# A change to a kernel

A Trainium2 kernel in Tile. Each change is traced through the code before it is run; then its result is given, and at the end why.

## The inputs

From the reference program:

~~~python
D_MODEL = 1024
BATCH = 1
SEQ = 1024
DEPTH = 1
SSM_WIDTH = D_MODEL // 2
SSM_GROUP_CH = 16
SSM_GROUPS = SSM_WIDTH // SSM_GROUP_CH
SSM_STATE = 64
SGU_WIDTH = D_MODEL // 2
SGU_HEADS = 8
SGU_HEAD_DIM = SGU_WIDTH // SGU_HEADS
SGU_CHUNK = 128
IN_WIDTH = SSM_WIDTH + 2 * SGU_WIDTH
N_GROUPS = 4
EXPERTS_PER_GROUP = 8
N_EXPERTS = N_GROUPS * EXPERTS_PER_GROUP
TOP_K = 2
D_FF_EXPERT = D_MODEL // 2
EXPERT_BLOCK = 128
RMS_EPS = 1e-6
LN_EPS = 1e-5
kernel_name = "hybrid_s5_sgu_hmoe_block"
_first_inputs = setup_inputs
_narrow_inputs = setup_inputs
~~~

## The kernel

This version passes the check below. Parts that the changes do not touch are left out, as marked.

~~~python
import math
from contextlib import ExitStack
import concourse.bass as bass
import concourse.tile as tile
from concourse import mybir
from concourse._compat import with_exitstack
from concourse.masks import make_identity
F32 = mybir.dt.float32
F32R = mybir.dt.float32r
BF16 = mybir.dt.bfloat16
I32 = mybir.dt.int32
U32 = mybir.dt.uint32
AF = mybir.ActivationFunctionType
OP = mybir.AluOpType
AX = mybir.AxisListType
PSUM = bass.MemoryType.PSUM
DRAM = bass.MemoryType.DRAM
P = 128
NT = 1024
DM = 1024
KD = DM // P
NJ = 8
CH = 128
NPAIR = 16
NSTATE = 64
HCH = 16
GB = 8
NBLK = 4
# ... lines 29 to 35 left out
NW2 = 4
NPART = 3
NONE = 4 * NT
TWO_PI = 2.0 * math.pi
ROUND = 12582912.0
@with_exitstack
def hybrid_block(ctx: ExitStack, tc: tile.TileContext, ins, out, dbg=None):
    nc = tc.nc
    V, A, G, T = nc.vector, nc.scalar, nc.gpsimd, nc.tensor
# ... lines 45 to 52 left out
    def k16(nm, shape, dt=F32):
        return pool.tile([P] + shape, dt, name=name(nm), tag="k16", bufs=N16)
    def k4(nm, shape, dt=F32):
        return pool.tile([P] + shape, dt, name=name(nm), tag="k4", bufs=N4)
    def const(nm, shape, dt=F32):
        return pool.tile(shape, dt, name=nm, tag=nm, bufs=1)
    def tmp(nm, shape, dt=F32, bufs=2):
        return pool.tile(shape, dt, name=name(nm), tag=nm, bufs=bufs)
    def ps_mm():
        return psum.tile([P, 512], F32, name=name("mm"), tag="mm", bufs=4)
    def ps_aux():
        return psum.tile([P, 512], F32, name=name("aux"), tag="aux", bufs=4)
    def tt(o, a, b, op, eng=V):
        eng.tensor_tensor(out=o, in0=a, in1=b, op=op)
    def stt(o, a, s, b, op0, op1, **kw):
        V.scalar_tensor_tensor(out=o, in0=a, scalar=s, in1=b, op0=op0, op1=op1, **kw)
    def ts(o, a, s1, s2=None, op0=OP.mult, op1=None, eng=V):
        if op1 is None:
            eng.tensor_scalar(out=o, in0=a, scalar1=s1, scalar2=None, op0=op0)
        else:
            eng.tensor_scalar(out=o, in0=a, scalar1=s1, scalar2=s2, op0=op0, op1=op1)
    def show(nm, ap):
        if dbg and nm in dbg:
            nc.sync.dma_start(out=dbg[nm], in_=ap)
    def act_copy(o, a):
        A.activation(out=o, in_=a, func=AF.Copy)
    def split(raw, hi, lo):
        A.activation(out=hi, in_=raw, func=AF.Copy)
        tt(lo, raw, hi.bitcast(F32), OP.subtract)
    def mm3(ps, lh, ll, rh, rl, first, last):
        T.matmul(out=ps, lhsT=lh, rhs=rh, start=first, stop=False)
        T.matmul(out=ps, lhsT=lh, rhs=rl, start=False, stop=False)
        T.matmul(out=ps, lhsT=ll, rhs=rh, start=False, stop=last)
# ... lines 86 to 89 left out
        V.tensor_scalar(out=yi, in0=a.bitcast(I32), scalar1=1, scalar2=None, op0=OP.arith_shift_right)
        V.tensor_scalar(out=yi, in0=yi, scalar1=-1.0, scalar2=float(0x5F3759DF), op0=OP.mult, op1=OP.add)
# ... lines 92 to 99 left out
    class Weight:
# ... lines 101 to 103 left out
        def load(self):
            if self.raw is None:
                self.raw = k4("wraw", self.shape)
                for view, src in self.sources:
                    nc.sync.dma_start(out=view(self.raw), in_=src)
        def split(self):
            if self.parts is None:
                self.load()
                if self.make:
                    self.parts = self.make()
                else:
                    self.parts = k4("wh", self.shape, F32R), k4("wl", self.shape, F32R)
                split(self.raw, *self.parts)
# ... lines 117 to 120 left out
    def cols(src, k0, nk, n0, n, make=None):
# ... lines 122 to 125 left out
    side = []
    starts = {}
    def pump():
        for g in list(side):
            if next(g, StopIteration) is StopIteration:
                side.remove(g)
    def run_units(n_load, n_split):
        late = None
        for i, (weights, pe, evac, ahead) in enumerate(units):
            for u in units[i:i + n_load + 1]:
                for w in u[0]:
                    w.load()
            if late:
                late()
            for u in units[i:i + n_split + 1]:
                for w in u[0]:
                    w.split()
            if ahead:
                ahead()
            side.extend(starts.pop(i, []))
            pump()
            pe()
            late = evac
        if late:
            late()
# ... lines 151 to 166 stand in the diff
    for nm, src, n in (("c", ins["c"][0], 8), ("g1", ins["norm1_g"][0], 8), ("b1", ins["b_ada"][0, 0:2 * DM], 16),
                       ("bg", ins["b_gate"][0], 16), ("bglu", ins["b_glu"][0], 4), ("lng", ins["sgu_ln_g"][0], 4),
                       ("dsk", ins["ssm_d"][0].rearrange("g h -> (g h)"), 4)):
        nc.scalar.dma_start(out=vrow[at:at + n, :], in_=src.rearrange("(k p) -> k p", p=P))
# ... lines 171 to 185 stand in the diff
        wa[b] = k16("wada", [KD, 2, 256])
        for s in range(2):
            n0 = s * DM + b * 256
# ... lines 189 to 194 stand in the diff
    V.tensor_copy(out=vcol[:, 0:nrow], in_=vps[:, 0:nrow])
    def col(nm, i=0, n=1):
        return vcol[:, rows[nm][0] + i:rows[nm][0] + i + n]
    csig = const("csig", [P, 8])
# ... lines 199 to 279 stand in the diff
        n = 1
        for s in shape:
            n *= s
        def view(t):
            t = t[:, :n]
            if len(shape) == 2:
                return t.rearrange("p (a b) -> p a b", a=shape[0])
            if len(shape) == 3:
                return t.rearrange("p (a b c) -> p a b c", a=shape[0], b=shape[1])
            return t
        u, w = view(u), view(w)
        tt(u, a_im, b_im, OP.mult, eng)
        tt(w, a_re, b_im, OP.mult, eng)
        tt(o_re, a_re, b_re, OP.mult, eng)
        tt(o_im, a_im, b_re, OP.mult, eng)
        tt(o_re, o_re, u, OP.add if conj_b else OP.subtract, eng)
# ... lines 296 to 377 stand in the diff
        tt(u, a_im, b_im, OP.mult, eng)
        tt(w, a_re, b_im, OP.mult, eng)
        tt(o_re, a_re, b_re, OP.mult, eng)
        tt(o_im, a_im, b_re, OP.mult, eng)
        tt(o_re, o_re, u, OP.subtract, eng)
        tt(o_im, o_im, w, OP.add, eng)
    tabs = {}
# ... lines 385 to 390 stand in the diff
              rv_re[:, r4, :, None].to_broadcast(S4), rv_im[:, r4, :, None].to_broadcast(S4),
              fb_re[:, r4, None, :].to_broadcast(S4), fb_im[:, r4, None, :].to_broadcast(S4), V)
        wre = tb[:, 2048:2560].rearrange("p (r i h) -> p r i h", r=4, i=8)
        wni = tb[:, 2560:3072].rearrange("p (r i h) -> p r i h", r=4, i=8)
        cmul4(wre, wni, pw_re[:, r4, 1:9, None].to_broadcast(S4), pw_im[:, r4, 1:9, None].to_broadcast(S4),
              ct_re[:, r4, None, :].to_broadcast(S4), ct_im[:, r4, None, :].to_broadcast(S4), G)
        ts(wni, wni, -1.0, None, eng=G)
        rre = tb[:, 3072:3584].rearrange("p (r a b) -> p r a b", r=4, a=8)
        rim = tb[:, 3584:4096].rearrange("p (r a b) -> p r a b", r=4, a=8)
        cmul4(rre, rim, rh_re[:, r4, :, None].to_broadcast(S4), rh_im[:, r4, :, None].to_broadcast(S4),
              rl_re[:, r4, None, :].to_broadcast(S4), rl_im[:, r4, None, :].to_broadcast(S4), G)
        yield
        ps = [ps_aux(), ps_aux()]
# ... lines 404 to 416 left out
        kpf = tmp("w2", [P, 512], bufs=NW2)[:, 0:240]
        kp = kpf.rearrange("p (q h) -> p q h", h=HCH)
        V.memset(kp[:, 8:15, :], 0.0)
        V.tensor_copy(out=kp[:, 0:8, :], in_=kps[:, 0:P].rearrange("p (j h) -> p j h", j=8))
        stt(kp[:, 7, :], mask16, col("dsk", b), kp[:, 7, :], OP.mult, OP.add)
        yield
        ps = [ps_aux(), ps_aux()]
        for i in range(8):
            T.transpose(ps[i // 4][:, i % 4 * P:(i % 4 + 1) * P], kpf[:, (7 - i) * HCH:(7 - i) * HCH + P], ident)
        yield
        tv = tb[:, 1024:2048].rearrange("p (g i h) -> p g i h", g=GB, i=8)
        for hf in range(2):
            act_copy(tv[:, :, hf * 4:hf * 4 + 4, :], ps[hf].rearrange("p (i g h) -> p g i h", i=4, g=GB))
# ... lines 430 to 443 stand in the diff
        for j in range(4 * h, 4 * h + 4):
            ts(xt[j], xt[j], rs1[:, j:j + 1], None)
        for k in range(KD):
            ps = ps_aux()
            for i in range(4):
                T.transpose(ps[:, i * P:(i + 1) * P], xt[4 * h + i][:, k * P:(k + 1) * P], ident)
            o = xht[k][:, h * 512:(h + 1) * 512]
            if k % 2:
# ... lines 452 to 462 stand in the diff
            za.extend(k4("za", [GB, 8, HCH]) for _ in range(NBLK))
        for b in range(NBLK):
            V.tensor_copy(out=za[b][:, :, j, :], in_=ps[:, b * P:(b + 1) * P].rearrange("p (g h) -> p g h", g=GB))
# ... lines 466 to 506 stand in the diff
    def za_unit(j):
        def pe():
            za_ps[j] = ps_mm()
            for k in range(KD):
                za_mm(za_ps[j], j, k)
        unit([], pe, lambda: za_read(j, za_ps[j]))
    for j in range(NA, NJ):
        za_unit(j)
    yt = {}
    def ssm(b):
        tb = tabs[b]
        ps = [ps_aux(), ps_aux()]
# ... lines 519 to 522 left out
        for hf in range(2):
# ... lines 524 to 526 left out
        for w in range(2):
            for g in range(GB):
                t_, r = g % 2, g // 2
                T.matmul(out=sps[w][64 * t_:64 * t_ + 64, r * P:(r + 1) * P],
                         lhsT=tb[:, w * 512 + g * 64:w * 512 + (g + 1) * 64], rhs=ut[:, g, :],
                         start=True, stop=True, tile_position=(0, 64 * t_))
        yield
        rre, rim = tb[:, 3072:3584], tb[:, 3584:4096]
        gr = k4("gr", [2, 512])
        t1_ = tmp("w2", [P, 512], bufs=NW2)
        t2_ = tmp("w2", [P, 512], bufs=NW2)
        tt(gr[:, 0], sps[0], rre, OP.mult)
        tt(t1_, sps[1], rim, OP.mult)
        tt(gr[:, 1], sps[1], rre, OP.mult)
        tt(t2_, sps[0], rim, OP.mult)
        tt(gr[:, 0], gr[:, 0], t1_, OP.subtract)
        tt(gr[:, 1], gr[:, 1], t2_, OP.add)
# ... lines 544 to 550 stand in the diff
        G.memset(hs[:, :, :, 0:1], 0.0)
        def s4(ap):
            return ap.rearrange("p (r c) -> p r c", r=4)[:, :, 0:P - 1]
        u1 = tmp("w2", [P, 512], bufs=NW2)
        u2 = tmp("w2", [P, 512], bufs=NW2)
        ho_re, ho_im = hs[:, 0, :, 1:P], hs[:, 1, :, 1:P]
        tt(s4(u1), s4(gr[:, 1]), s4(rim), OP.mult, G)
        tt(ho_re, s4(gr[:, 0]), s4(rre), OP.mult, G)
        tt(ho_re, ho_re, s4(u1), OP.add, G)
        tt(s4(u2), s4(gr[:, 0]), s4(rim), OP.mult, G)
        tt(ho_im, s4(gr[:, 1]), s4(rre), OP.mult, G)
        tt(ho_im, ho_im, s4(u2), OP.subtract, G)
        yield
        yield
        ps = [ps_aux(), ps_aux()]
        for t_ in range(2):
            sl = slice(64 * t_, 64 * t_ + 64)
# ... lines 568 to 576 left out
        for t_ in range(2):
# ... lines 578 to 584 left out
        for hf in range(2):
# ... lines 586 to 589 left out
    def gate_units(d, s):
        w = cols(wgate, 0, KD, s * DM + d * P, P)
        box = {}
        def half(hf):
            sl = slice(hf * 512, (hf + 1) * 512)
            def pe():
                box[hf] = ps_mm()
                for k in range(KD):
                    mm3(box[hf], w.hi(k), w.lo(k), xh(k, sl), xl(k, sl), k == 0, k == KD - 1)
            def evac():
                if hf == 0:
                    box["g"] = k4("gate", [NT])
                A.activation(out=box["g"][:, sl], in_=box[hf], func=AF.Sigmoid, bias=col("bg", 8 * s + d))
                if hf == 1:
                    nc.gpsimd.dma_start(out=gdram[s][d], in_=box["g"])
            unit([w], pe, evac)
        half(0)
        half(1)
    first_gate = len(units)
# ... lines 609 to 613 left out
    def sgu_tables():
        wsr = k4("wsr", [8, P])
        nc.sync.dma_start(out=wsr, in_=ins["sgu_w"][0].rearrange("h t s -> t h s"))
        lnb = k4("lnb", [512])
        nc.sync.dma_start(out=lnb, in_=ins["sgu_ln_b"][0].rearrange("(o n) -> o n", o=1).to_broadcast([P, 512]))
        for t_ in range(2):
            nc.sync.dma_start(out=bias2[64 * t_:64 * t_ + 64],
                              in_=ins["sgu_b"][0].rearrange("(a t) s -> t a s", t=2)[t_:t_ + 1].to_broadcast([64, 4, P]))
        yield
        G.affine_select(out=wsr, in_=wsr, pattern=[[0, 8], [-1, P]], compare_op=OP.is_ge, fill=0.0, base=0, channel_multiplier=1)
        yield
        ps = [ps_aux(), ps_aux()]
        for h in range(8):
            T.transpose(ps[h // 4][:, h % 4 * P:(h % 4 + 1) * P], wsr[:, h, :], ident)
        yield
        wst = sg["wst"] = k4("wst", [8, P])
        for hf in range(2):
            act_copy(wst[:, hf * 4:hf * 4 + 4].rearrange("p h t -> p (h t)"), ps[hf])
        yield
        ps = ps_aux()
        for ct in range(4):
            for t_ in range(2):
                h = 2 * ct + t_
                T.matmul(out=ps[64 * t_:64 * t_ + 64, ct * P:(ct + 1) * P], lhsT=lnb[:, h * 64:(h + 1) * 64],
                         rhs=wst[:, h, :], start=True, stop=True, tile_position=(0, 64 * t_))
        yield
        tt(bias2, bias2, ps.rearrange("p (a t) -> p a t", a=4), OP.add)
    def sgu_mix(m, zps):
        sl = slice(m * P, (m + 1) * P)
        if m == 0:
            sg["mixed"] = k16("mixed", [4, NT])
        mixed = sg["mixed"]
        zv = tmp("w2", [P, 512], bufs=NW2)
        A.activation(out=zv, in_=zps, func=AF.Gelu_apprx_tanh)
        st = tmp("bst", [P, 6])
        V.bn_stats(out=st, in_=zv)
        mv = tmp("bmv", [P, 2])
        V.bn_aggr(out=mv, in_=st)
        rs = tmp("rsv", [P, 1])
# ... lines 653 to 658 stand in the diff
            for t_ in range(2):
                h = 2 * ct + t_
                T.matmul(out=mx[64 * t_:64 * t_ + 64, ct * P:(ct + 1) * P], lhsT=zv[:, h * 64:(h + 1) * 64],
                         rhs=sg["wst"][:, h, :], start=True, stop=True, tile_position=(0, 64 * t_))
        yield
        for ct in range(4):
            stt(mixed[:, ct, sl], mx[:, ct * P:(ct + 1) * P], col("lng", ct), bias2[:, ct], OP.mult, OP.add)
    wv = [cols(w_in, 2 * q, 2, 1024, 512) for q in range(4)]
    def zv_unit(m):
        sl = slice(m * P, (m + 1) * P)
        box = {}
        def pe():
            box[0] = ps_mm()
            for k in range(KD):
# ... lines 673 to 678 left out
    first_zv = len(units)
# ... lines 680 to 682 left out
    def zu_units(ct):
        w = cols(w_in, 0, KD, 512 + ct * P, P)
        def half(hf):
            sl = slice(hf * 512, (hf + 1) * 512)
            box = {}
            def pe():
                box[0] = ps_mm()
                for k in range(KD):
                    mm3(box[0], w.hi(k), w.lo(k), xh(k, sl), xl(k, sl), k == 0, k == KD - 1)
            def evac():
                if hf == 0:
                    ybh.append(k4("ybh", [NT], F32R))
                    ybl.append(k4("ybl", [NT], F32R))
                ug = tmp("w2", [P, 512], bufs=NW2)
                A.activation(out=ug, in_=box[0], func=AF.Gelu_apprx_tanh)
                tt(ug, ug, sg["mixed"][:, ct, sl], OP.mult)
                split(ug, ybh[ct][:, sl], ybl[ct][:, sl])
            unit([w], pe, evac)
        half(0)
        half(1)
    first_zu = len(units)
    for ct in range(4):
        zu_units(ct)
    ytp = {}
    def yt_split():
        ytp["h"] = k16("yth", [4, NT], F32R)
        for b in range(NBLK):
            ytp[b] = k4("ytl", [NT], F32R)
            split(yt[b], ytp["h"][:, b], ytp[b])
            yield
    wglu = [cols(ins["w_glu"][0], 2 * q, 2, 0, 512) for q in range(2)]
    yap = []
    def glu_unit(ct, hf):
        sl = slice(hf * 512, (hf + 1) * 512)
        cw = slice(ct * P, (ct + 1) * P)
# ... lines 718 to 734 left out
    for ct in range(4):
        for hf in range(2):
# ... lines 737 to 748 left out
    def branch_units(d):
# ... lines 750 to 756 left out
        def pe(s, hf):
            sl = slice(hf * 512, (hf + 1) * 512)
# ... lines 759 to 763 left out
        def evac(s, hf):
            if not mg:
                mg.extend(k16("mg", [KD, 512]) for _ in range(2))
            sl = slice(hf * 512, (hf + 1) * 512)
# ... lines 768 to 796 left out
    def mod_rows(which):
        for i in which:
# ... lines 799 to 820 left out
            pss = [ps_aux(), ps_aux()]
            for q in range(4):
                T.matmul(out=pss[q // 2][:, q % 2 * 256:(q % 2 + 1) * 256], lhsT=ident[:, 32 * q:32 * q + 1].to_broadcast([P, P]),
                         rhs=m[:, 0:256], start=True, stop=True)
            if i == 4:
                n2 = bcast_row(ins["norm2_g"][0], "n2g")
            yield
            for h in range(2):
                act_copy(o[:, h * 512:(h + 1) * 512], pss[h])
            if i == 4:
                stt(o, o, 1.0, n2, OP.add, OP.mult)
    def bcast_row(src, nm):
        t = k4(nm, [DM])
# ... lines 834 to 865 stand in the diff
        t = k4("h", [DM])
        nc.sync.dma_start(out=t, in_=x[j * P:(j + 1) * P, :])
        hres.append(t)
    def small(nm, n=1, dt=F32):
        return tmp("r_" + nm, [P, n], dt)
    def first_max(vals, n, nm):
        m = small(nm + "m")
        V.tensor_reduce(out=m, in_=vals, axis=AX.X, op=OP.max)
        e = small(nm + "e", 8)[:, :n]
        ts(e, vals, m, None, OP.is_equal)
        stt(e, e, -8.0, iota8[:, :n], OP.mult, OP.add)
        ix = small(nm + "i")
        V.tensor_reduce(out=ix, in_=e, axis=AX.X, op=OP.min)
# ... lines 879 to 881 left out
    def route(j):
        sl = slice(j * P, (j + 1) * P)
        h = hres[j]
        xn2 = k4("xn2", [DM])
        sq = tmp("sq", [P, 1])
        A.activation(out=xn2, in_=h, func=AF.Square, accum_out=sq)
# ... lines 888 to 898 left out
        for hf in range(2):
# ... lines 900 to 911 left out
        A.activation(out=ex4, in_=L[:, 0:4], func=AF.Exp, bias=ngm, accum_out=gs)
# ... lines 913 to 915 left out
        V.tensor_reduce(out=s8, in_=pr_.rearrange("p g e -> p e g"), axis=AX.X, op=OP.add)
# ... lines 917 to 920 left out
        ex = small("ex")
        tt(ex, m2, m1, OP.subtract)
        A.activation(out=ex, in_=ex, func=AF.Exp)
# ... lines 924 to 929 left out
        V.reciprocal(out=pg, in_=gs)
        dn = small("dn")
        ts(dn, ex, 1.0, None, OP.add)
        V.reciprocal(out=dn, in_=dn)
        rv = tmp("r_rv", [P, 2, 2], I32)
        V.tensor_copy(out=rv[:, :, 0], in_=rowid[:, j])
# ... lines 936 to 940 left out
        T.matmul(out=pps_[:, 0:NEXP], lhsT=before, rhs=mb, start=True, stop=False)
        T.matmul(out=pps_[:, 0:NEXP], lhsT=ones, rhs=cum, start=False, stop=True)
# ... lines 943 to 989 left out
    wx = {}
    for j in range(2, NJ):
        for n in range(2):
            unit([], lambda j=j, n=n: out_mm(j, n, range(KD)), lambda j=j, n=n: out_read(j, n),
# ... lines 994 to 1006 stand in the diff
    cps_ = ps_aux()
    T.matmul(out=cps_[:, 0:NEXP], lhsT=ones, rhs=cum, start=True, stop=True)
    thr = const("thr", [P, 7])
    ts(thr, iota[:, 0:7], float(P), float(P), OP.mult, OP.add)
    over = const("over", [P, NEXP, 7])
    cnt = const("cnt", [P, NEXP])
    def overflow():
        V.tensor_copy(out=cnt, in_=cps_[:, 0:NEXP])
        tt(over, cnt[:, :, None].to_broadcast([P, NEXP, 7]), thr[:, None, :].to_broadcast([P, NEXP, 7]), OP.is_gt)
        V.tensor_reduce(out=cnt, in_=over, axis=AX.X, op=OP.add)
        ts(nxi[:, 0:NEXP], cnt, 1.0, None, OP.add)
        V.tensor_reduce(out=anyo, in_=cnt, axis=AX.X, op=OP.max)
        ts(nxi[:, NEXP:NEXP + 1], anyo, 1.0, float(NEXP), OP.min, OP.mult)
# ... lines 1020 to 1024 left out
    V.tensor_copy(out=yidx, in_=tb_[:, :, 0])
# ... lines 1026 to 1042 left out
        G.indirect_dma_start(out=xg, out_offset=None, in_=xrows[:, :],
                             in_offset=bass.IndirectOffsetOnAxis(ap=xi, axis=0),
                             bounds_check=NT - 1, oob_is_err=False)
# ... lines 1046 to 1061 left out
        A.activation(out=hid, in_=hp[0], func=AF.Silu)
# ... lines 1063 to 1082 left out
        return G.indirect_dma_start(out=ybuf[:, :], out_offset=bass.IndirectOffsetOnAxis(ap=yi, axis=0),
                                    in_=yo, in_offset=None, bounds_check=2 * NT - 1, oob_is_err=False)
# ... lines 1085 to 1137 left out
    for _ in range(N16):
# ... lines 1139 to 1143 left out
    for hf in range(2):
        x_turn(xg[0], *xt_[0], hf)
    overflow()
    for at, (nm, e, i) in enumerate(stream):
# ... lines 1148 to 1199 left out
    for j in range(NJ):
        sl = slice(j * P, (j + 1) * P)
# ... lines 1202 to 1204 left out
        sq = tmp("sq", [P, 1])
        oo = k4("oo", [DM])
        A.activation(out=oo, in_=h, func=AF.Square, accum_out=sq)
# ... lines 1208 to 1217 left out
def kernel(**inputs):
# ... lines 1219 to 1225 left out
    for nm in _INS:
        a = _np.ascontiguousarray(inputs[nm])
        arrays[f"in_{nm}"] = a
        args[nm] = nc.dram_tensor(f"in_{nm}", a.shape, _mybir.dt.from_np(a.dtype), kind="ExternalInput").ap()
# ... lines 1230 to 1234 left out
~~~

## The check

Each version is built for the chip and then run in the instruction-level simulator with its race detector on. The run must end, and the outputs must be finite and agree with the reference within bounds. A version can fail by a data race, a semaphore race, a deadlock, NaN or inf, wrong values, a read of memory that it has not written, or a refusal by the build. The simulator fills memory that was never written with NaN and refuses most reads of bytes that still belong to an earlier tile. Tile gives a tile its slot at its first write; tiles of one tag take their slots in the order in which the code first writes them, while other ready work may be reordered; a deadlock over slots is found when the kernel is built.

## Change 1, to the kernel above

~~~diff
--- before.py
+++ after.py
@@ -151,16 +151,8 @@
     ctx.enter_context(tc.manual_schedule())
     ident = const("ident", [P, P])
     make_identity(nc, ident)
-    xt = []
-    for j in range(NJ):
-        t = k4("x", [DM])
-        nc.sync.dma_start(out=t, in_=x[j * P:(j + 1) * P, :])
-        xt.append(t)
-    prow = k4("prow", [3, P])[0:16]
-    nc.scalar.dma_start(out=prow[:, 0, :], in_=ins["ssm_a_re"][0].rearrange("(r t) n -> r (t n)", t=2))
-    nc.scalar.dma_start(out=prow[:, 1, :], in_=ins["ssm_a_im"][0].rearrange("(r t) n -> r (t n)", t=2))
-    lstep = const("lstep", [16, 2])
-    nc.scalar.dma_start(out=lstep, in_=ins["ssm_log_step"][0].rearrange("(r t) -> r t", t=2))
+    mask16 = const("mask16", [P, HCH])
+    V.tensor_reduce(out=mask16, in_=ident.rearrange("p (g h) -> p h g", h=HCH), axis=AX.X, op=OP.add)
     vrow = k4("vrow", [P])[0:64]
     rows = {}
     at = 0
@@ -171,15 +163,11 @@
         rows[nm] = (at, n)
         at += n
     nrow = at
-    pq = k4("pq", [4, NPAIR, HCH])
-    br, bi, ct_re, ct_im = (pq[:, i] for i in range(4))
-    for t_, src in ((br, ins["ssm_b_re"][0]), (bi, ins["ssm_b_im"][0])):
-        for s in range(2):
-            nc.gpsimd.dma_start(out=t_[s * 64:(s + 1) * 64], in_=src.rearrange("(r t) n h -> t n r h", t=2)[s])
-    cc = k4("cc", [2, NBLK, 2, NSTATE])
-    for w, src in enumerate((ins["ssm_c_re"][0], ins["ssm_c_im"][0])):
-        for s in range(2):
-            nc.gpsimd.dma_start(out=cc[:, w, :, s, :], in_=src.rearrange("(b g) h n -> (g h) b n", b=NBLK))
+    prow = k4("prow", [3, P])[0:16]
+    lstep = const("lstep", [16, 2])
+    nc.scalar.dma_start(out=lstep, in_=ins["ssm_log_step"][0].rearrange("(r t) -> r t", t=2))
+    nc.scalar.dma_start(out=prow[:, 0, :], in_=ins["ssm_a_re"][0].rearrange("(r t) n -> r (t n)", t=2))
+    nc.scalar.dma_start(out=prow[:, 1, :], in_=ins["ssm_a_im"][0].rearrange("(r t) n -> r (t n)", t=2))
     wada = ins["w_ada"][0]
     wa = {}
     def load_mod(b):
@@ -189,6 +177,21 @@
             nc.sync.dma_start(out=wa[b][:, :, s, :], in_=wada[:, n0:n0 + 256].rearrange("(k p) n -> p k n", p=P))
     w_in = ins["w_in"][0]
     wz = [cols(w_in, 2 * q, 2, 0, 512) for q in range(4)]
+    xt = [k4("x", [DM]) for _ in range(NJ)]
+    def load_x(h):
+        for j in range(4 * h, 4 * h + 4):
+            nc.sync.dma_start(out=xt[j], in_=x[j * P:(j + 1) * P, :])
+    load_x(0)
+    load_mod(0)
+    load_x(1)
+    load_mod(1)
+    wz[0].load()
+    load_mod(2)
+    wz[1].load()
+    load_mod(3)
+    pq = k4("pq", [4, NPAIR, HCH])
+    br, bi, ct_re, ct_im = (pq[:, i] for i in range(4))
+    cc = k4("cc", [2, NBLK, 2, NSTATE])
     vps = ps_aux()
     T.transpose(vps[:, 0:nrow], vrow[0:nrow, :], ident[0:nrow, 0:nrow])
     vcol = const("vcol", [P, 64])
@@ -199,81 +202,7 @@
     A.activation(out=csig, in_=col("c", 0, 8), func=AF.Sigmoid)
     cact = const("cact", [P, 8])
     tt(cact, csig, col("c", 0, 8), OP.mult)
-    spt = k4("sp", [64, 16])
-    spn = [0]
-    def sm(nm):
-        spn[0] += 1
-        return spt[:, spn[0] - 1]
-    def vexp(o, a, n, p):
-        k, r, q, e, m = (sm("ex")[:p, :n] for _ in range(5))
-        e = e.bitcast(I32)
-        ts(m, a, -87.3, None, OP.is_ge)
-        ts(r, a, -87.3, 89.0, OP.max, OP.min)
-        ts(k, r, 1.4426950408889634, ROUND, OP.mult, OP.add)
-        ts(k, k, -ROUND, None, OP.add)
-        stt(r, k, -0.693359375, r, OP.mult, OP.add)
-        stt(r, k, 2.12194440e-4, r, OP.mult, OP.add)
-        ts(q, r, 1.0 / 5040, None)
-        for c in (1.0 / 720, 1.0 / 120, 1.0 / 24, 1.0 / 6, 0.5, 1.0):
-            stt(q, q, c, r, OP.add, OP.mult)
-        ts(q, q, 1.0, None, OP.add)
-        ts(e, k, 127.0, 8388608.0, OP.add, OP.mult)
-        tt(q, q, m, OP.mult)
-        tt(o, q, e.bitcast(F32), OP.mult)
-    dt2 = const("dt2", [16, 2])
-    vexp(dt2, lstep, 2, 16)
-    V.tensor_copy(out=prow[:, 2, :].rearrange("r (t n) -> r t n", t=2),
-                  in_=dt2[:, :, None].to_broadcast([16, 2, NSTATE]))
-    pps = ps_aux()
-    for i in range(3):
-        T.transpose(pps[:, i * 16:(i + 1) * 16], prow[:, i, :], ident[0:16, 0:16])
-    par = const("par", [P, 3, 16])
-    V.tensor_copy(out=par.rearrange("p a r -> p (a r)"), in_=pps[:, 0:48])
-    lam_re = sm("lr")
-    ts(lam_re, par[:, 0, :], -1e-4, None, OP.min)
-    lam_im = par[:, 1, :]
-    dtq = par[:, 2, :]
-    xr = sm("xr")
-    tt(xr, lam_re, dtq, OP.mult)
-    mag = sm("mag")
-    vexp(mag, xr, 16, P)
-    th = sm("th")
-    tt(th, lam_im, dtq, OP.mult)
-    kk = sm("kk")
-    ts(kk, th, 1.0 / TWO_PI, ROUND, OP.mult, OP.add)
-    ts(kk, kk, -ROUND, None, OP.add)
-    c1 = 6.28125
-    c2 = 0.00193500518798828125
-    c3 = TWO_PI - c1 - c2
-    for cst in (c1, c2, c3):
-        stt(th, kk, -cst, th, OP.mult, OP.add)
-    ts(th, th, 0.25, None)
-    z = sm("z")
-    tt(z, th, th, OP.mult)
-    sn = sm("sn")
-    cs = sm("cs")
-    ts(sn, z, 1.0 / 362880, None)
-    for c in (-1.0 / 5040, 1.0 / 120, -1.0 / 6):
-        stt(sn, sn, c, z, OP.add, OP.mult)
-    stt(sn, sn, 1.0, th, OP.add, OP.mult)
-    ts(cs, z, -1.0 / 3628800, None)
-    for c in (1.0 / 40320, -1.0 / 720, 1.0 / 24, -0.5):
-        stt(cs, cs, c, z, OP.add, OP.mult)
-    ts(cs, cs, 1.0, None, OP.add)
-    t0 = sm("t0")
-    t1 = sm("t1")
-    for _ in range(2):
-        tt(t0, sn, sn, OP.mult)
-        stt(sn, sn, 2.0, cs, OP.mult, OP.mult)
-        ts(cs, t0, -2.0, 1.0, OP.mult, OP.add)
-    pp = k4("pp", [50, NPAIR])
-    def pslice(o, n):
-        return pp[:, o:o + n].rearrange("p n r -> p (n r)").rearrange("p (r n) -> p r n", n=n)
-    pw_re, pw_im, rv_re, rv_im, rh_re, rh_im = (pslice(o, n) for o, n in ((0, 9), (9, 9), (18, 8), (26, 8), (34, 8), (42, 8)))
-    V.memset(pw_re[:, :, 0], 1.0)
-    V.memset(pw_im[:, :, 0], 0.0)
-    tt(pw_re[:, :, 1], mag, cs, OP.mult)
-    tt(pw_im[:, :, 1], mag, sn, OP.mult)
+    S = {}
     def cmul(o_re, o_im, a_re, a_im, b_re, b_im, shape, eng=V, conj_b=False, nm="cm"):
         u = tmp("w2", [P, 512], bufs=NW2)
         w = tmp("w2", [P, 512], bufs=NW2)
@@ -296,82 +225,176 @@
         tt(o_im, o_im, w, OP.subtract if conj_b else OP.add, eng)
     def bc(ap, n):
         return ap.to_broadcast([P, NPAIR, n])
-    for lo_, n in ((1, 1), (2, 2), (4, 4)):
-        cmul(pw_re[:, :, lo_ + 1:lo_ + 1 + n], pw_im[:, :, lo_ + 1:lo_ + 1 + n],
-             pw_re[:, :, 1:1 + n], pw_im[:, :, 1:1 + n],
-             bc(pw_re[:, :, lo_:lo_ + 1], n), bc(pw_im[:, :, lo_:lo_ + 1], n), [NPAIR, n])
-    for j in range(8):
-        V.tensor_copy(out=rv_re[:, :, j], in_=pw_re[:, :, 7 - j])
-        V.tensor_copy(out=rv_im[:, :, j], in_=pw_im[:, :, 7 - j])
-    den = sm("den")
-    tt(den, lam_re, lam_re, OP.mult)
-    tt(t0, lam_im, lam_im, OP.mult)
-    tt(den, den, t0, OP.add)
-    V.reciprocal(out=den, in_=den)
-    nr = sm("nr")
-    ts(nr, pw_re[:, :, 1], -1.0, None, OP.add)
-    f_re = sm("f_re")
-    f_im = sm("f_im")
-    ai1 = pw_im[:, :, 1]
-    tt(f_re, nr, lam_re, OP.mult)
-    tt(t0, ai1, lam_im, OP.mult)
-    tt(f_re, f_re, t0, OP.add)
-    tt(f_re, f_re, den, OP.mult)
-    tt(f_im, ai1, lam_re, OP.mult)
-    tt(t0, nr, lam_im, OP.mult)
-    tt(f_im, f_im, t0, OP.subtract)
-    tt(f_im, f_im, den, OP.mult)
-    pr = k4("pr", [4, NPAIR, HCH])
-    fb_re, fb_im, rl_re, rl_im = (pr[:, i] for i in range(4))
-    cmul(fb_re, fb_im, br, bi, bc(f_re[:, :, None], HCH), bc(f_im[:, :, None], HCH), [NPAIR, HCH])
-    mag8 = sm("mag8")
-    tt(mag8, mag, mag, OP.mult)
-    tt(mag8, mag8, mag8, OP.mult)
-    tt(mag8, mag8, mag8, OP.mult)
-    ph = k4("ph", [2, NPAIR, 10])
-    ph_re, ph_im = ph[:, 0], ph[:, 1]
-    def unit_phase(re, im):
-        tt(t0, re, re, OP.mult)
-        tt(t1, im, im, OP.mult)
-        tt(t0, t0, t1, OP.add)
-        ts(t0, t0, -0.5, 1.5, OP.mult, OP.add)
-        tt(re, re, t0, OP.mult)
-        tt(im, im, t0, OP.mult)
-    V.tensor_copy(out=ph_re[:, :, 0], in_=cs)
-    ts(ph_im[:, :, 0], sn, -1.0, None)
-    unit_phase(ph_re[:, :, 0], ph_im[:, :, 0])
-    for l in range(9):
-        a_re, a_im = ph_re[:, :, l], ph_im[:, :, l]
-        o_re, o_im = ph_re[:, :, l + 1], ph_im[:, :, l + 1]
-        tt(t0, a_im, a_im, OP.mult)
-        tt(o_re, a_re, a_re, OP.mult)
-        tt(o_re, o_re, t0, OP.subtract)
-        stt(o_im, a_re, 2.0, a_im, OP.mult, OP.mult)
-        unit_phase(o_re, o_im)
-    for re, im, base, lv in ((rl_re, rl_im, 3, 4), (rh_re, rh_im, 7, 3)):
-        V.memset(re[:, :, 0], 1.0)
-        V.memset(im[:, :, 0], 0.0)
-        for l in range(lv):
-            n = 1 << l
-            cmul(re[:, :, n:2 * n], im[:, :, n:2 * n], re[:, :, 0:n], im[:, :, 0:n],
-                 bc(ph_re[:, :, base + l:base + l + 1], n), bc(ph_im[:, :, base + l:base + l + 1], n), [NPAIR, n])
-    cb = k4("cb", [2, NPAIR, 2, HCH])
-    cb_re, cb_in = cb[:, 0], cb[:, 1]
-    G.memset(cb_re, 0.0)
-    G.memset(cb_in, 0.0)
-    for w, ct in enumerate((ct_re, ct_im)):
-        cps = ps_aux()
-        for b in range(NBLK):
-            T.transpose(cps[:, b * P:(b + 1) * P], cc[:, w, b].rearrange("p s n -> p (s n)"), ident)
-        cv = cps.rearrange("p (r t h) -> p r t h", t=2, h=HCH)
+    def ssm_params():
+        spt = k4("sp", [64, 16])
+        spn = [0]
+        def sm(nm):
+            spn[0] += 1
+            return spt[:, spn[0] - 1]
+        def vexp(o, a, n, p):
+            k, r, q, e, m = (sm("ex")[:p, :n] for _ in range(5))
+            e = e.bitcast(I32)
+            ts(m, a, -87.3, None, OP.is_ge)
+            ts(r, a, -87.3, 89.0, OP.max, OP.min)
+            ts(k, r, 1.4426950408889634, ROUND, OP.mult, OP.add)
+            ts(k, k, -ROUND, None, OP.add)
+            stt(r, k, -0.693359375, r, OP.mult, OP.add)
+            stt(r, k, 2.12194440e-4, r, OP.mult, OP.add)
+            ts(q, r, 1.0 / 5040, None)
+            for c in (1.0 / 720, 1.0 / 120, 1.0 / 24, 1.0 / 6, 0.5, 1.0):
+                stt(q, q, c, r, OP.add, OP.mult)
+            ts(q, q, 1.0, None, OP.add)
+            ts(e, k, 127.0, 8388608.0, OP.add, OP.mult)
+            tt(q, q, m, OP.mult)
+            tt(o, q, e.bitcast(F32), OP.mult)
+        yield
+        dt2 = const("dt2", [16, 2])
+        vexp(dt2, lstep, 2, 16)
+        yield
+        V.tensor_copy(out=prow[:, 2, :].rearrange("r (t n) -> r t n", t=2),
+                      in_=dt2[:, :, None].to_broadcast([16, 2, NSTATE]))
+        pps = ps_aux()
+        for i in range(3):
+            T.transpose(pps[:, i * 16:(i + 1) * 16], prow[:, i, :], ident[0:16, 0:16])
+        par = const("par", [P, 3, 16])
+        V.tensor_copy(out=par.rearrange("p a r -> p (a r)"), in_=pps[:, 0:48])
+        yield
+        lam_re = sm("lr")
+        ts(lam_re, par[:, 0, :], -1e-4, None, OP.min)
+        lam_im = par[:, 1, :]
+        dtq = par[:, 2, :]
+        xr = sm("xr")
+        tt(xr, lam_re, dtq, OP.mult)
+        mag = sm("mag")
+        vexp(mag, xr, 16, P)
+        yield
+        th = sm("th")
+        tt(th, lam_im, dtq, OP.mult)
+        kk = sm("kk")
+        ts(kk, th, 1.0 / TWO_PI, ROUND, OP.mult, OP.add)
+        ts(kk, kk, -ROUND, None, OP.add)
+        c1 = 6.28125
+        c2 = 0.00193500518798828125
+        c3 = TWO_PI - c1 - c2
+        for cst in (c1, c2, c3):
+            stt(th, kk, -cst, th, OP.mult, OP.add)
+        ts(th, th, 0.25, None)
+        yield
+        z = sm("z")
+        tt(z, th, th, OP.mult)
+        sn = sm("sn")
+        cs = sm("cs")
+        ts(sn, z, 1.0 / 362880, None)
+        for c in (-1.0 / 5040, 1.0 / 120, -1.0 / 6):
+            stt(sn, sn, c, z, OP.add, OP.mult)
+        stt(sn, sn, 1.0, th, OP.add, OP.mult)
+        ts(cs, z, -1.0 / 3628800, None)
+        for c in (1.0 / 40320, -1.0 / 720, 1.0 / 24, -0.5):
+            stt(cs, cs, c, z, OP.add, OP.mult)
+        ts(cs, cs, 1.0, None, OP.add)
+        yield
+        t0 = sm("t0")
+        t1 = sm("t1")
+        for _ in range(2):
+            tt(t0, sn, sn, OP.mult)
+            stt(sn, sn, 2.0, cs, OP.mult, OP.mult)
+            ts(cs, t0, -2.0, 1.0, OP.mult, OP.add)
+        yield
+        pp = k4("pp", [50, NPAIR])
+        def pslice(o, n):
+            return pp[:, o:o + n].rearrange("p n r -> p (n r)").rearrange("p (r n) -> p r n", n=n)
+        pw_re, pw_im, rv_re, rv_im, rh_re, rh_im = (pslice(o, n) for o, n in ((0, 9), (9, 9), (18, 8), (26, 8), (34, 8), (42, 8)))
+        V.memset(pw_re[:, :, 0], 1.0)
+        V.memset(pw_im[:, :, 0], 0.0)
+        tt(pw_re[:, :, 1], mag, cs, OP.mult)
+        tt(pw_im[:, :, 1], mag, sn, OP.mult)
+        for lo_, n in ((1, 1), (2, 2), (4, 4)):
+            cmul(pw_re[:, :, lo_ + 1:lo_ + 1 + n], pw_im[:, :, lo_ + 1:lo_ + 1 + n],
+                 pw_re[:, :, 1:1 + n], pw_im[:, :, 1:1 + n],
+                 bc(pw_re[:, :, lo_:lo_ + 1], n), bc(pw_im[:, :, lo_:lo_ + 1], n), [NPAIR, n])
+            if n != 2:
+                yield
+        for j in range(8):
+            V.tensor_copy(out=rv_re[:, :, j], in_=pw_re[:, :, 7 - j])
+            V.tensor_copy(out=rv_im[:, :, j], in_=pw_im[:, :, 7 - j])
+            if j == 7:
+                yield
+        den = sm("den")
+        tt(den, lam_re, lam_re, OP.mult)
+        tt(t0, lam_im, lam_im, OP.mult)
+        tt(den, den, t0, OP.add)
+        V.reciprocal(out=den, in_=den)
+        nr = sm("nr")
+        ts(nr, pw_re[:, :, 1], -1.0, None, OP.add)
+        f_re = sm("f_re")
+        f_im = sm("f_im")
+        ai1 = pw_im[:, :, 1]
+        tt(f_re, nr, lam_re, OP.mult)
+        tt(t0, ai1, lam_im, OP.mult)
+        tt(f_re, f_re, t0, OP.add)
+        tt(f_re, f_re, den, OP.mult)
+        tt(f_im, ai1, lam_re, OP.mult)
+        tt(t0, nr, lam_im, OP.mult)
+        tt(f_im, f_im, t0, OP.subtract)
+        tt(f_im, f_im, den, OP.mult)
+        yield
+        pr = k4("pr", [4, NPAIR, HCH])
+        fb_re, fb_im, rl_re, rl_im = (pr[:, i] for i in range(4))
+        cmul(fb_re, fb_im, br, bi, bc(f_re[:, :, None], HCH), bc(f_im[:, :, None], HCH), [NPAIR, HCH])
+        yield
+        mag8 = sm("mag8")
+        tt(mag8, mag, mag, OP.mult)
+        tt(mag8, mag8, mag8, OP.mult)
+        tt(mag8, mag8, mag8, OP.mult)
+        ph = k4("ph", [2, NPAIR, 10])
+        ph_re, ph_im = ph[:, 0], ph[:, 1]
+        def unit_phase(re, im):
+            tt(t0, re, re, OP.mult)
+            tt(t1, im, im, OP.mult)
+            tt(t0, t0, t1, OP.add)
+            ts(t0, t0, -0.5, 1.5, OP.mult, OP.add)
+            tt(re, re, t0, OP.mult)
+            tt(im, im, t0, OP.mult)
+        V.tensor_copy(out=ph_re[:, :, 0], in_=cs)
+        ts(ph_im[:, :, 0], sn, -1.0, None)
+        unit_phase(ph_re[:, :, 0], ph_im[:, :, 0])
+        for l in range(9):
+            a_re, a_im = ph_re[:, :, l], ph_im[:, :, l]
+            o_re, o_im = ph_re[:, :, l + 1], ph_im[:, :, l + 1]
+            tt(t0, a_im, a_im, OP.mult)
+            tt(o_re, a_re, a_re, OP.mult)
+            tt(o_re, o_re, t0, OP.subtract)
+            stt(o_im, a_re, 2.0, a_im, OP.mult, OP.mult)
+            if l in (1, 3, 5, 7, 8):
+                unit_phase(o_re, o_im)
+                yield
+        for re, im, base, lv in ((rl_re, rl_im, 3, 4), (rh_re, rh_im, 7, 3)):
+            V.memset(re[:, :, 0], 1.0)
+            V.memset(im[:, :, 0], 0.0)
+            for l in range(lv):
+                n = 1 << l
+                cmul(re[:, :, n:2 * n], im[:, :, n:2 * n], re[:, :, 0:n], im[:, :, 0:n],
+                     bc(ph_re[:, :, base + l:base + l + 1], n), bc(ph_im[:, :, base + l:base + l + 1], n), [NPAIR, n])
+                if l % 2:
+                    yield
+        cb = k4("cb", [2, NPAIR, 2, HCH])
+        cb_re, cb_in = cb[:, 0], cb[:, 1]
+        G.memset(cb_re, 0.0)
+        G.memset(cb_in, 0.0)
+        for w, ct in enumerate((ct_re, ct_im)):
+            cps = ps_aux()
+            for b in range(NBLK):
+                T.transpose(cps[:, b * P:(b + 1) * P], cc[:, w, b].rearrange("p s n -> p (s n)"), ident)
+            cv = cps.rearrange("p (r t h) -> p r t h", t=2, h=HCH)
+            for s in range(2):
+                V.tensor_copy(out=ct[s * 64:(s + 1) * 64], in_=cv[s * 64:(s + 1) * 64, :, s, :])
+            yield
         for s in range(2):
-            V.tensor_copy(out=ct[s * 64:(s + 1) * 64], in_=cv[s * 64:(s + 1) * 64, :, s, :])
-    for s in range(2):
-        sl = slice(s * 64, (s + 1) * 64)
-        V.tensor_copy(out=cb_re[sl, :, s, :], in_=ct_re[sl])
-        ts(cb_in[sl, :, s, :], ct_im[sl], -1.0, None)
-    mask16 = const("mask16", [P, HCH])
-    V.tensor_reduce(out=mask16, in_=ident.rearrange("p (g h) -> p h g", h=HCH), axis=AX.X, op=OP.add)
+            sl = slice(s * 64, (s + 1) * 64)
+            V.tensor_copy(out=cb_re[sl, :, s, :], in_=ct_re[sl])
+            ts(cb_in[sl, :, s, :], ct_im[sl], -1.0, None)
+        S.update(pw=(pw_re, pw_im), rv=(rv_re, rv_im), rh=(rh_re, rh_im), fb=(fb_re, fb_im), rl=(rl_re, rl_im),
+                 ct=(ct_re, ct_im), cb=(cb_re, cb_in), mag8=mag8)
     def cmul4(o_re, o_im, a_re, a_im, b_re, b_im, eng):
         u = tmp("w2", [P, 512], bufs=NW2).rearrange("p (r a b) -> p r a b", r=4, a=8)
         w = tmp("w2", [P, 512], bufs=NW2).rearrange("p (r a b) -> p r a b", r=4, a=8)
@@ -385,6 +408,8 @@
     def build_tables(b):
         tb = tabs[b] = k16("tab", [4096])
         r4 = slice(4 * b, 4 * b + 4)
+        (pw_re, pw_im), (rv_re, rv_im), (rh_re, rh_im), (rl_re, rl_im), (fb_re, fb_im), (ct_re, ct_im), (cb_re, cb_in) = (
+            S[nm] for nm in ("pw", "rv", "rh", "rl", "fb", "ct", "cb"))
         sb = k4("sbr", [2, 512])
         S4 = [P, 4, 8, HCH]
         cmul4(sb[:, 0].rearrange("p (r j h) -> p r j h", r=4, j=8), sb[:, 1].rearrange("p (r j h) -> p r j h", r=4, j=8),
@@ -430,14 +455,11 @@
     ssq = const("ssq1", [P, 8])
     rs1 = const("rs1", [P, 8])
     xht = [k4("xht", [NT]) for _ in range(KD)]
-    for h in range(2):
+    def norm_half(h):
         sl = slice(4 * h, 4 * h + 4)
         for j in range(4 * h, 4 * h + 4):
-            sq2 = tmp("w2", [P, 512], bufs=NW2)
-            A.activation(out=sq2, in_=xt[j][:, 0:512], func=AF.Square, accum_out=ssq[:, j:j + 1])
-            part = tmp("sqp", [P, 1])
-            A.activation(out=sq2, in_=xt[j][:, 512:DM], func=AF.Square, accum_out=part)
-            tt(ssq[:, j:j + 1], ssq[:, j:j + 1], part, OP.add)
+            sq = k4("sqs", [DM])
+            A.activation(out=sq, in_=xt[j], func=AF.Square, accum_out=ssq[:, j:j + 1])
         ms = tmp("ms", [P, 4])
         ts(ms, ssq[:, sl], 1.0 / DM, RMS_EPS, OP.mult, OP.add)
         rsqrt(rs1[:, sl], ms, 4)
@@ -452,11 +474,37 @@
                 V.tensor_copy(out=o, in_=ps)
             else:
                 act_copy(o, ps)
+    mcs = {}
+    def mod_block(b):
+        mps = ps_aux()
+        for k in range(KD):
+            for q in range(4):
+                T.matmul(out=mps[32 * q:32 * q + 32, 0:P], lhsT=cact[:, k:k + 1].to_broadcast([P, 32]),
+                         rhs=wa[b][:, k, q // 2, (q % 2) * P:(q % 2 + 1) * P],
+                         start=(k == 0), stop=(k == KD - 1), tile_position=(0, 32 * q))
+        mrow = tmp("mrow", [P, P])
+        act_copy(mrow, mps[:, 0:P])
+        tps = ps_aux()
+        T.transpose(tps[:, 0:P], mrow, ident)
+        mc = mcs[b] = tmp("mc", [P, 4], bufs=4)
+        mcv = mc.rearrange("p (s i) -> p s i", s=2)
+        tt(mcv, tps[:, 0:P].rearrange("p (s i z) -> p s i z", s=2, i=2)[:, :, :, 0],
+           col("b1", 0, 16).rearrange("p (s k) -> p s k", s=2)[:, :, 2 * b:2 * b + 2], OP.add)
+        stt(mc[:, 2:4], mc[:, 2:4], 1.0, col("g1", 2 * b, 2), OP.add, OP.mult)
     xn = {}
     def xh(k, sl):
         return xn[0, k // 4][:, k % 4, sl]
     def xl(k, sl):
         return xn[1, k // 4][:, k % 4, sl]
+    def xn_block(b):
+        mc = mcs[b]
+        if b % 2 == 0:
+            for lv in range(2):
+                xn[lv, b // 2] = k16(f"xn{lv}{b // 2}", [4, NT], F32R)
+        for i in range(2):
+            k = 2 * b + i
+            ts(xht[k], xht[k], mc[:, 2 + i:3 + i], mc[:, i:i + 1], OP.mult, OP.add)
+            split(xht[k], xh(k, slice(None)), xl(k, slice(None)))
     za = []
     def za_read(j, ps):
         if not za:
@@ -466,41 +514,45 @@
     def za_mm(ps, j, k):
         cs_ = slice(j, NT, 8)
         mm3(ps, xh(k, cs_), xl(k, cs_), wz[k // 2].hi(k % 2), wz[k // 2].lo(k % 2), k == 0, k == KD - 1)
+    def ssm_setup():
+        for i, _ in enumerate(ssm_params()):
+            if i % 3 == 2:
+                yield
+        first = build_tables(0)
+        for _ in range(3):
+            yield next(first)
+        second = build_tables(1)
+        for g in (first, second):
+            for _ in g:
+                yield
     NA = 4
-    load_mod(0)
-    wz[0].load()
-    load_mod(1)
-    wz[1].load()
+    norm_half(0)
+    mod_block(0)
+    norm_half(1)
+    wz[0].split()
+    xn_block(0)
+    mod_block(1)
     acc = [ps_mm() for _ in range(NA)]
     for b in range(4):
-        mps = ps_aux()
-        for k in range(KD):
-            for q in range(4):
-                T.matmul(out=mps[32 * q:32 * q + 32, 0:P], lhsT=cact[:, k:k + 1].to_broadcast([P, 32]),
-                         rhs=wa[b][:, k, q // 2, (q % 2) * P:(q % 2 + 1) * P],
-                         start=(k == 0), stop=(k == KD - 1), tile_position=(0, 32 * q))
         if b < 2:
-            load_mod(b + 2)
             wz[b + 2].load()
-        mrow = tmp("mrow", [P, P])
-        act_copy(mrow, mps[:, 0:P])
-        tps = ps_aux()
-        T.transpose(tps[:, 0:P], mrow, ident)
-        mc = tmp("mc", [P, 4])
-        mcv = mc.rearrange("p (s i) -> p s i", s=2)
-        tt(mcv, tps[:, 0:P].rearrange("p (s i z) -> p s i z", s=2, i=2)[:, :, :, 0],
-           col("b1", 0, 16).rearrange("p (s k) -> p s k", s=2)[:, :, 2 * b:2 * b + 2], OP.add)
-        stt(mc[:, 2:4], mc[:, 2:4], 1.0, col("g1", 2 * b, 2), OP.add, OP.mult)
-        wz[b].split()
-        if b % 2 == 0:
-            for lv in range(2):
-                xn[lv, b // 2] = k16(f"xn{lv}{b // 2}", [4, NT], F32R)
-        for i in range(2):
-            k = 2 * b + i
-            ts(xht[k], xht[k], mc[:, 2 + i:3 + i], mc[:, i:i + 1], OP.mult, OP.add)
-            split(xht[k], xh(k, slice(None)), xl(k, slice(None)))
-            for j in range(NA):
-                za_mm(acc[j], j, k)
+        if b == 1:
+            for t_, src in ((br, ins["ssm_b_re"][0]), (bi, ins["ssm_b_im"][0])):
+                for s in range(2):
+                    nc.sync.dma_start(out=t_[s * 64:(s + 1) * 64], in_=src.rearrange("(r t) n h -> t n r h", t=2)[s])
+            for w, src in enumerate((ins["ssm_c_re"][0], ins["ssm_c_im"][0])):
+                for s in range(2):
+                    nc.sync.dma_start(out=cc[:, w, :, s, :], in_=src.rearrange("(b g) h n -> (g h) b n", b=NBLK))
+            side.append(ssm_setup())
+        if b < 3:
+            wz[b + 1].split()
+            xn_block(b + 1)
+        for j in range(NA):
+            for i in range(2):
+                za_mm(acc[j], j, 2 * b + i)
+        if b < 2:
+            mod_block(b + 2)
+        pump()
     for j in range(NA):
         za_read(j, acc[j])
     za_ps = {}
@@ -544,7 +596,7 @@
         for w in range(2):
             for r in range(4):
                 V.tensor_tensor_scan(out=gr[:, w, r * P:(r + 1) * P],
-                                     data0=mag8[:, 4 * b + r:4 * b + r + 1].to_broadcast([P, P]),
+                                     data0=S["mag8"][:, 4 * b + r:4 * b + r + 1].to_broadcast([P, P]),
                                      data1=gr[:, w, r * P:(r + 1) * P], initial=0.0, op0=OP.mult, op1=OP.add)
         yield
         hs = k4("hs", [2, 4, P])
@@ -653,6 +705,7 @@
         ts(mv[:, 1:2], mv[:, 1:2], LN_EPS, None, OP.add)
         rsqrt(rs, mv[:, 1:2], 1)
         ts(zv, zv, mv[:, 0:1], rs, OP.subtract, OP.mult)
+        yield
         yield
         mx = ps_aux()
         for ct in range(4):
@@ -834,32 +887,34 @@
         nc.sync.dma_start(out=t, in_=src.rearrange("(o n) -> o n", o=1).to_broadcast([P, DM]))
         return t
     wr = const("wr", [P, KD, 36])
-    nc.gpsimd.dma_start(out=wr[:, :, 0:4], in_=ins["w_router_group"][0].rearrange("(k p) g -> p k g", p=P))
-    for g in range(4):
-        nc.gpsimd.dma_start(out=wr[:, :, 4 + 8 * g:12 + 8 * g],
-                            in_=ins["w_router_expert"][0, g].rearrange("(k p) e -> p k e", p=P))
     rb = const("rb", [P, 36])
-    nc.gpsimd.dma_start(out=rb[:, 0:4], in_=ins["b_router_group"][0].rearrange("(o n) -> o n", o=1).to_broadcast([P, 4]))
-    nc.gpsimd.dma_start(out=rb[:, 4:36], in_=ins["b_router_expert"][0].rearrange("g e -> (g e)").rearrange("(o n) -> o n", o=1).to_broadcast([P, 32]))
     iota = const("iota", [P, 8])
-    G.iota(iota, pattern=[[1, 8]], base=0, channel_multiplier=0, allow_small_or_imprecise_dtypes=True)
     iota8 = const("iota8", [P, 8])
-    ts(iota8, iota, 8.0, None, OP.add)
     ones = const("ones", [P, P], BF16)
-    V.memset(ones, 1.0)
     before = const("before", [P, P], BF16)
-    G.affine_select(out=before, in_=ones, pattern=[[1, P]], compare_op=OP.is_gt, fill=0.0, base=0, channel_multiplier=-1)
     rowid = const("rowid", [P, NJ, 2], I32)
-    G.iota(rowid, pattern=[[P, NJ], [NT, 2]], base=0, channel_multiplier=1)
     cum = const("cum", [P, NEXP], BF16)
-    V.memset(cum, 0.0)
     table = dram.tile([NT * NEXP, 2], I32, name="table")
     ybuf = dram.tile([2 * NT, DM], F32, name="ybuf")
     xrows = dram.tile([NT, DM], F32, name="xrows")
-    empty = k4("empty", [512], I32)
-    G.memset(empty, 0)
-    G.memset(empty.rearrange("p (a w) -> p a w", w=2)[:, :, 0], NONE)
-    nc.gpsimd.dma_start(out=table.rearrange("(p a) w -> p (a w)", p=P), in_=empty)
+    def router_constants():
+        nc.sync.dma_start(out=wr[:, :, 0:4], in_=ins["w_router_group"][0].rearrange("(k p) g -> p k g", p=P))
+        for g in range(4):
+            nc.sync.dma_start(out=wr[:, :, 4 + 8 * g:12 + 8 * g],
+                                in_=ins["w_router_expert"][0, g].rearrange("(k p) e -> p k e", p=P))
+        nc.sync.dma_start(out=rb[:, 0:4], in_=ins["b_router_group"][0].rearrange("(o n) -> o n", o=1).to_broadcast([P, 4]))
+        nc.sync.dma_start(out=rb[:, 4:36], in_=ins["b_router_expert"][0].rearrange("g e -> (g e)").rearrange("(o n) -> o n", o=1).to_broadcast([P, 32]))
+        G.iota(iota, pattern=[[1, 8]], base=0, channel_multiplier=0, allow_small_or_imprecise_dtypes=True)
+        ts(iota8, iota, 8.0, None, OP.add)
+        V.memset(ones, 1.0)
+        G.affine_select(out=before, in_=ones, pattern=[[1, P]], compare_op=OP.is_gt, fill=0.0, base=0, channel_multiplier=-1)
+        G.iota(rowid, pattern=[[P, NJ], [NT, 2]], base=0, channel_multiplier=1)
+        V.memset(cum, 0.0)
+        empty = k4("empty", [512], I32)
+        G.memset(empty, 0)
+        G.memset(empty.rearrange("p (a w) -> p a w", w=2)[:, :, 0], NONE)
+        nc.gpsimd.dma_start(out=table.rearrange("(p a) w -> p (a w)", p=P), in_=empty)
+        yield
     hres = []
     scatters = []
     def h_load(j):
@@ -994,13 +1049,10 @@
                  out_prep(j + 1) if n == 0 else None)
     starts[first_glu] = [mod_rows([2, 3, 4])]
     starts[first_out + 1] = [mod_rows([5])]
-    side.extend((build_tables(0), build_tables(1)))
-    for b, at_ in ((0, 2), (1, 8), (2, 20), (3, 32)):
-        starts[first_gate + at_] = [ssm(b)]
-    starts[first_gate + 14] = [build_tables(2)]
-    starts[first_gate + 20].append(build_tables(3))
-    starts[first_gate + 26] = [sgu_tables()]
-    starts[first_zu + 5] = [yt_split()]
+    for at_, g in ((first_gate + 8, ssm(0)), (first_gate + 14, ssm(1)), (first_gate + 19, build_tables(2)),
+                   (first_gate + 25, build_tables(3)), (first_gate + 25, ssm(2)), (first_gate + 31, ssm(3)),
+                   (first_zv + 4, router_constants()), (first_gate + 24, sgu_tables()), (first_zu + 3, yt_split())):
+        starts.setdefault(at_, []).append(g)
     run_units(2, 1)
     while side:
         pump()
~~~

### Trace

1. Hunks, in the diff's order.
- `mask16` moves up; the `xt`, `prow` and `lstep` loads leave this place.
- `prow` and `lstep` load after `vrow`; the `pq`/`cc` DMAs leave.
- Sync-queue loads: `xt` (tag k4), all four `wa` (tag k16), `wz[0]`, `wz[1]`; `pq` and `cc` are only declared.
- The SSM parameter code becomes the generator `ssm_params`, with results in `S`; inside the loop over l, `unit_phase` runs only at l = 1, 3, 5, 7, 8.
- `build_tables` reads `S`.
- `norm_half`: one `Square` over 1024 columns into a k4 tile `sqs`.
- `mod_block` (aux PSUM, `mc` with bufs=4) and `xn_block` are split out.
- `ssm_setup` is new; the b loop is reordered; the `pq`/`cc` DMAs are issued at b == 1 on `nc.sync`.
- The scan reads `S["mag8"]`.
- `sgu_mix` gains a second `yield` before `mx`.
- The router constants become a generator, with their input loads on `nc.sync`.
- New start indices for the side generators.

2. Operand legality. The DMAs moved to `nc.sync` are plain copies into F32 tiles with no transpose or accumulate; the input dtypes are not printed. `sqs` is [128, 1024] F32 in SBUF, written by ScalarE with `accum_out=ssq[:, j:j + 1]`; each column j is written once, before `ts(ms, ssq[:, sl], ...)`. `mask16` reads `ident` directly after `make_identity`. All are legal as printed.

3. Prologue order. Is each operand of `za_mm(acc[j], j, 2*b+i)` written first?
- Before the loop: `norm_half(0)`, `mod_block(0)`, `norm_half(1)`, `wz[0].split()`, `xn_block(0)` (k = 0, 1, both halves of `xht` present), `mod_block(1)`.
- b=0: `xn_block(1)` uses `mcs[1]`; matmuls k = 0, 1; `mod_block(2)`.
- b=1: `wz[2].split()`, `xn_block(2)` creates `xn[*,1]`; k = 2, 3; `mod_block(3)`.
- b=2: `xn_block(3)` uses `mcs[3]`; k = 4, 5.
- b=3: k = 6, 7 with `stop`.
Each `acc[j]` is its own mm tile, 4 of 4 slots, with `start` at k == 0 only. The four `mc` tiles fit bufs=4. Every producer precedes its reader.

4. `pq` and `cc`. The DMAs stand before `side.append(ssm_setup())`, so `br`, `bi` and `cc` are written before the first pump. `ct_re`/`ct_im` are written on partitions 0–63 and 64–127 before `cb` copies them.

5. `ssm_setup` timing. The yields of `ssm_params` number 7 (start to angle doubling) + 2 + 1 + 1 + 1 + 5 + 3 + 2 = 22. With i in 0..21, `i % 3 == 2` holds 7 times. Pump 8 runs `S.update` and the first segment of `build_tables(0)`. Three yields of `build_tables` are printed, so three `next(first)` calls succeed. Lines 404–416 are left out, but the passing gap from `build_tables(2)` at +14 to `ssm(2)` at +20 points to a yield count Y of at most 6. Table 0 then ends by pump 8+Y ≤ 14 and table 1 by 8+2Y ≤ 20. With three loop pumps and `first_gate` = 4 za units, `ssm(0)` starts at pump 3+13 = 16 and `ssm(1)` at pump 22. Both tables are complete in time. The gaps 19→25 and 25→31 keep the six trips of the passing code.

6. Phase accuracy. At most two squarings now pass between renormalisations, so a magnitude error grows about 4× before correction, to a few fp32 roundings. That is too small to move the outputs.

7. Slots. k16 holds `wa[0..3]` at first, then `wa[1..3]` and two `xn`, then `wa[3]` and four `xn`: 5 at the peak. The passing code held four `xn` and two tables, 6. For k4, `sqs` adds tiles while the eight `xt` are live, but `sp`, `pp`, `pr`, `ph`, `cb`, `pq` and `cc` are no longer written at that point. `N4` and `N16` are left out, so no total can be formed. At +26, `sgu_tables` and `build_tables(3)` each take two aux tiles while `ssm(2)` may hold two; where those are read is left out. A slot deadlock is possible here and not shown.

8. `router_constants` starts at `first_zv + 4` and runs whole in one pump. `route` belongs to the output units, far later; `thr` and `cps_` follow `run_units`. `yt_split` at `first_zu + 3` reads `yt[3]` at `first_zu + 6`, while `ssm(3)` starts one trip earlier than before. `sgu_tables` ends at +29, earlier than before. None of these reads overtakes its writer.

9. The extra `yield` in `sgu_mix`. Is `mixed` complete when the zu units read it? The writer is `stt(mixed[:, ct, sl], mx[...], ...)` in the last segment. The reader is `tt(ug, ug, sg["mixed"][:, ct, sl], OP.mult)` in the zu `evac`. In `run_units`, trip i runs `late()` (the evac of unit i−1), then `pump()`, then `pe()`.
- Let Z = `first_zu`. Unit Z is (ct 0, hf 0) and unit Z+1 is (ct 0, hf 1), which reads columns 512..1023. Its evac is traced in `late()` of trip Z+2, ahead of that trip's pump.
- Columns 896..1023 come from m = 7. Lines 673–678 and 680–682, which launch `sgu_mix` and add the zv units, are left out. The printed lines show only definitions between them and `first_zu`, so on those lines the last zv unit is Z−1, and its `pe()` follows the pump of trip Z−1.
- The first segment reads `zps`, so it is traced after that `pe()` and at best before the pump of trip Z.
- Passing code, best case: pump Z does the `mx` matmuls, pump Z+1 does the `stt` writes, `late()` of Z+2 reads. The margin is zero trips; a launch one pump later would already have failed.
- New code, same best case: pump Z only crosses the added `yield`, pump Z+1 does the matmuls, pump Z+2 does the writes.
The read in `late()` of Z+2 is now traced before the write of `mixed[:, 0, 896:1024]`.

10. The other trips. For m = 3, launch is at Z−4 and the write at Z−2; unit Z reads it at Z+1. For m = 6 the write is at Z+1, in time. For ct = 1, hf 1 is read at Z+4, after the write. Only (ct 0, m 7) is hit. Tile records dependencies from the traced access history, so the later `stt` is ordered behind the read; this is not a race. The bytes lie in a k16 slot not yet written under the name `mixed`, either unwritten or still an earlier tile's.

11. Weighing. The early read of step 9 follows from trace order and occurs on every schedule, provided no hidden unit stands between the last zv unit and Z; the zero margin in the passing code fits that reading. A slot deadlock at build (step 7) would come first but is only possible. The forecast is a refused read of `mixed[:, 0, 896:1024]` in the evac of the second zu unit.

Verdict before the run: it reads memory that it has not written, or goes out of bounds (chance of passing: 22 in 100).

### Result

The version read memory that it had not written, or went out of bounds.

~~~text
RuntimeError: Attempt to read data for sbuf tensor mixed_352_2664 (id: 260) accessed memory that's potentially conflicting with
  - tab_248_1934 (line 54, id: 195)
~~~

## Trying a fix

Step 9 found this fault. The message names `mixed_352_2664` (id 260), some of whose bytes still belong to `tab_248_1934` (id 195); it names no columns. The repair restores one trip for m = 7 alone, since step 10 clears every other m.

~~~diff
--- before.py
+++ after.py
@@ -706,5 +706,6 @@
         rsqrt(rs, mv[:, 1:2], 1)
         ts(zv, zv, mv[:, 0:1], rs, OP.subtract, OP.mult)
-        yield
+        if m < NJ - 1:
+            yield
         yield
         mx = ps_aux()
~~~

With m = 7 back on its earlier trip count, its `stt` is traced in pump Z+1 and the evac of unit Z+1 reads after it, in trip Z+2. Now m = 6 and m = 7 take `mx` in the same pump, two of four aux slots, while no other printed generator should hold any. The launch lines are left out, and the refused read may have hidden a later fault in `yt_split` or routing; both seem less likely than a pass. Chance of passing: 84 in 100.

The patched version passed the check.

The pass confirms that restoring one trip for m = 7 is enough, and that no later fault was hidden from this check; the patched version was not run on a chip. The patch cures the fault by tracing the write before the read. It gives up the added `yield` for the last block, while m = 0 to 6 keep it. Dropping that `yield` for every m would give up more of the change. The two-of-four aux count rests partly on left-out lines.

## Why change 1 failed

Tile takes dependencies from trace order, so a write traced later cannot feed an earlier read. `run_units` calls `late()` before `pump()`, and before the change the two yields of `sgu_mix`, one before `mx` and one after its matmuls, put the last block's write in the last pump before its read, with no spare trip.

A chip would multiply by leftover table values and give wrong output (not run).

The trace in hindsight. The forecast was right, and step 9 decided it. It rested on left-out launch lines and an inferred zero margin. The runs bear both out: the patched version differs only in the trip count of m = 7 and passes, so the write falls at pump Z+1 with one `yield` before `mx` and at Z+2 with two. One sentence of step 5 is false: the gap 25→31 does not keep a gap of the passing code, where `build_tables(3)` started at +20 and `ssm(3)` at +32, twelve trips apart; the gap for table 2 was six. The patched version passed with the shorter gap. Step 5 also guessed the yield count of `build_tables`, and step 8 placed `route` from partly printed lines. Step 7's peak of 5 k16 tiles holds for the prologue only: once `ssm_setup` has built both tables, the changed code also holds four `xn` and two tables, 6. The failing run reached the simulator, which settles step 7's slot deadlock: none. Step 10's open choice resolves to an earlier tile's bytes.

To carry over. When a `yield` is added to a generator pumped by `run_units`, or units are reordered, count, for each block, the trip whose pump traces its write against the trip whose `late()` first reads those bytes. The evac is traced before that trip's pump, so the write must fall in an earlier trip; an earlier read of other bytes of the tile does not matter.
